# A change to a kernel

A Trainium2 kernel in raw Bass. Each change is traced through the code before it is run; then its result is given, and at the end why.

## The inputs

From the reference program:

~~~python
D_MODEL = 1024
BATCH = 1
SEQ = 512
DEPTH = 1
CHUNK = 64
SGU_BLOCK = 128
D_A = 1024
A_GROUPS = 8
A_GROUP_DIM = D_A // A_GROUPS
D_B = 1024
POOL_WINDOWS = (2, 4, 8, 16)
B_GROUPS = len(POOL_WINDOWS)
B_GROUP_DIM = D_B // B_GROUPS
D_C = 1024
CONV_WIDTH = 3
N_BRANCH = 3
SPLIT_SIZES = (D_A, D_A, D_A, D_B, D_B, D_C, D_C, D_C, D_C, N_BRANCH * D_MODEL)
N_IN = sum(SPLIT_SIZES)
SPLIT_OFFSETS = tuple(int(o) for o in np.cumsum(SPLIT_SIZES)[:-1])
RMS_EPS = 1e-6
LN_EPS = 1e-5
DEPTH_2 = 2
N_EVEN = (DEPTH_2 + 1) // 2
N_ODD = DEPTH_2 // 2
EPS = 1e-6
W_A = 1024
S5_GROUP = 16
S5_GROUPS = W_A // S5_GROUP
S5_STATE = 64
S5_DT_MIN = 1e-3
S5_DT_MAX = 1e-1
W_B = 1024
CONV_K = 31
EV_INNER = W_A + W_B
EV_IN = 2 * W_A + 3 * W_B
GLA_HEADS = 4
GLA_DV = 2048
GLA_DK = GLA_DV // 2
GLA_HK = GLA_DK // GLA_HEADS
GLA_HV = GLA_DV // GLA_HEADS
GLA_LOWRANK = 16
GLA_TAU = 16.0
GLA_CHUNK = 64
OD_IN = 2 * GLA_DK + 2 * GLA_DV + GLA_LOWRANK
_drawn_inputs = setup_inputs
def setup_inputs(seed=0):
    out = dict(first_inputs(seed))
    for name, value in second_inputs(seed + 1).items():
        if name != "x":
            out[name + "_2"] = value
    return out
def setup_inputs(seed=0):
    import zlib
    import numpy as np
    out = dict(_drawn_inputs(seed))
    spreads = {}
    factors = {'sgu_ln_g': 4.017,
     'sgu_ln_b': 8.0,
     'sgu_b': 3.22,
     'pool_b': 8.0,
     'conv_b': 8.0,
     's5_lambda_re_2': 200.0,
     's5_b_glu_2': 8.0,
     'conv_ln_b_2': 3.204,
     's5_lambda_im_2': 28.376,
     's5_log_dt_2': 30.528,
     's5_b_re_2': 38.88,
     's5_b_im_2': 39.656,
     's5_c_re_2': 39.024,
     's5_c_im_2': 38.84}
    for name, (base, spread) in spreads.items():
        noise = np.random.default_rng([zlib.crc32(name.encode()), seed]).standard_normal(out[name].shape)
        drawn = base * np.exp(spread * noise) if base else spread * noise
        out[name] = __import__('jax').numpy.asarray(drawn.astype(out[name].dtype))
    for name, factor in factors.items():
        out[name] = (out[name] * factor).astype(out[name].dtype)
    return out
~~~

## The kernel

This version passes the check below. Parts that the changes do not touch are left out, as marked.

~~~python
from contextlib import ExitStack
import numpy as np
import concourse.bass as bass
from concourse import mybir
F32 = mybir.dt.float32
F32R = mybir.dt.float32r
U32 = mybir.dt.uint32
ALU = mybir.AluOpType
ACT = mybir.ActivationFunctionType
P = 128
SEQ = 512
D = 1024
KT = D // P
TT = SEQ // P
# ... lines 15 to 31 left out
HEADS = 4
HK = 256
HV = 512
# ... lines 35 to 132 left out
V_AT, R_AT, QK_AT = 0, 4, 8
HST = 5
HSEQ_ACT, HSEQ_DVE = 6, 13
def out_at(last):
    return QK_AT if last else QK_AT + 4
def head_base(h):
    return h * HEAD_CHUNKS + (N_STATIC + 4)
def loaded(h, at, last=False):
    before = 16 * transfers(N_STATIC - RING) + 32
    return h * 80 + before + {V_AT: 16, R_AT: 32, QK_AT: 48 if last else 64, QK_AT + 4: 80}[at]
# ... lines 143 to 145 left out
class Order:
    def __init__(self, eng, sem):
        self.eng, self.sem, self.n, self.base = eng, sem, 0, 0
    def inc(self, instruction):
        instruction.then_inc(self.sem, 1)
        self.n += 1
        return self.n
    def wait(self, n=None):
        self.eng.wait_ge(self.sem, self.base + (self.n if n is None else n))
def three_branch_s5_gla_kernel(nc, a, out):
    ctx = ExitStack()
    with ctx:
# ... lines 158 to 178 left out
        YH = put("YH", "YH", [KT, SEQ], F32R)
        YL = put("YL", "YL", [KT, SEQ], F32R)
        ident = put("ident", "ident", [P])
# ... lines 182 to 185 left out
        CH = put("CH", "R1", [KT, PPAD + SEQ])
        U = put("U", "R2", [KT, SEQ])
        X = put("X", "R3", [TT, D])
        WIN = put("WIN", "R3", [3, PPAD + SEQ])
# ... lines 190 to 219 left out
        STAT = put("STAT", "SMALL", [4, 4], skip=272)
        BNA = put("BNA", "SMALL", [4, 2], skip=336)
        EPS = put("EPS", "SMALL", [2], skip=368)
# ... lines 223 to 235 left out
        XST = put("XST", "SMALL", [10, TT])
# ... lines 237 to 250 left out
        S = put("S", "YH", [2, PAIRS, NCH])
# ... lines 252 to 256 left out
        ET = put("ET", "R1", [2, SEQ], skip=12288)
# ... lines 258 to 261 left out
        KE = put("KE", "R4", [2, SEQ], skip=4096)
# ... lines 263 to 268 left out
        RR = put("RR", "R5", [4, SEQ], skip=8192)
# ... lines 270 to 276 left out
        OH = put("OH", "YH", [4, SEQ], F32R)
        OL = put("OL", "YH", [4, SEQ], F32R, skip=8192)
# ... lines 279 to 288 left out
        ON = put("ON", "YL", [TT, HV], skip=8192)
        KX = put("KX", "YL", [2, SEQ], skip=8192)
        QX = put("QX", "YL", [2, SEQ], F32R, skip=12288)
        PS = ctx.enter_context(nc.psum_tensor("PS", [P, 8, NC], F32))
# ... lines 293 to 299 left out
        w_hi, w_lo, weights_used = sem("w_hi"), sem("w_lo"), sem("weights_used")
# ... lines 301 to 333 left out
        e_abs, g_scan, e_q, e_ke, e_d, dec_in, qd_done, kx_done, qx_done = (sem(n) for n in (
            "e_abs", "g_scan", "e_q", "e_ke", "e_d", "dec_in", "qd_done", "kx_done", "qx_done"))
        lr_out, g_out, kt_out, sc_out, d_out, o_out, ot_out = (sem(n) for n in (
            "lr_out", "g_out", "kt_out", "sc_out", "d_out", "o_out", "ot_out"))
        qk_copied, v_copied, r_copied, kt_copied = (sem(n) for n in (
            "qk_copied", "v_copied", "r_copied", "kt_copied"))
        g_read, ats_copied, on_done, y2_add = (sem(n) for n in (
            "g_read", "ats_copied", "on_done", "y2_add"))
        o_sq, o_std, o_f, o_hi, o_lo, rr_in, st_done = (sem(n) for n in (
            "o_sq", "o_std", "o_f", "o_hi", "o_lo", "rr_in", "st_done"))
        y2_zero = sem("y2_zero")
# ... lines 345 to 349 left out
        halves_done, y2_half, yg_done = sem("halves_done"), sem("y2_half"), sem("yg_done")
        def col(name, kt, n=1):
# ... lines 352 to 371 left out
        A, B = [PS[:, 4 + m, :] for m in range(4)], [PS[:, m, :] for m in range(4)]
        def turned_x2(t):
            return PS[:, 2 * (t % 2):2 * (t % 2) + 2, :].rearrange("p b (k n) -> p (b k) n", n=P)
        def tile_of(x, t):
            return x[:, :, t * P:(t + 1) * P]
# ... lines 377 to 379 left out
        def _(sp):
# ... lines 381 to 394 left out
            def halves_out(dst, src, which):
                for g in range(2):
                    half = slice(64 * g, 64 * g + 64)
                    sp.dma_start(dst[half, :, half], src(half)).then_inc(which, 16)
            def chunk(n, src, first=False):
# ... lines 400 to 402 left out
                elif n >= RING:
                    sp.wait_ge(w_lo, n - RING + 1)
# ... lines 405 to 418 left out
            def section(name, src, col0, rows=D):
                n0 = chunks_before(name + ".0")
# ... lines 421 to 428 left out
                with sp.Fori(0, 2) as u:
                    for q in range(per):
                        slot = q % RING
                        sp.wait_ge(w_lo, u * per + (n0 + q - RING + 1))
# ... lines 433 to 519 left out
            def head_chunk(n, j, pieces):
                if summed(N_STATIC - 1) and n is N_STATIC and j < RING:
                    sp.wait_ge(w_neg, n + (j - RING + 1) - SUM_FROM)
                else:
                    sp.wait_ge(w_lo, n + (j - RING + 1))
# ... lines 525 to 529 left out
            def qk_in(n, h):
                for q in range(4):
                    head_chunk(n, q, [(0, HK, in_rows(q, h * HK, HK)), (HK, HK, in_rows(q, h * HK + HEADS * HK, HK))])
# ... lines 533 to 535 left out
            def values_in(n, h):
                for q in range(4):
                    head_chunk(n, V_AT + q, [(0, HV, in_rows(q, h * HV + 2 * HEADS * HK, HV))])
            values_in(N_STATIC, 0)
            gu_rows(0)
            def head(h, last, first=False):
# ... lines 542 to 546 left out
                for q in range(4):
                    head_chunk(n, R_AT + q, [(0, HV, in_rows(q, h * HV + (2 * HEADS * HK + HEADS * HV), HV))])
                if not last:
                    sp.wait_ge(g_out, h + 1)
                    gu_rows(h + 1)
                    qk_in(n + QK_AT, h + 1)
                for u in range(2):
                    for q in range(2):
                        head_chunk(n, out_at(last) + 2 * u + q,
                                   [(0, NC, od_out[bass.ds(h * HV + q * 2 * P, 2 * P), u * NC:(u + 1) * NC])])
            head(0, False, True)
# ... lines 558 to 564 stand in the diff
                sp.dma_start(tokens(out[0])[:, t, :], YO2[:, t, :]).then_inc(fin_out, 16)
            sp.wait_ge(fin_out, 16 * TT)
        @block.gpsimd
        def _(pool):
            seq = Order(pool, pool_seq)
            seq.inc(pool.memset(ident[:, :], 0.0))
            seq.inc(pool.memset(MJ8[:, :, :], 1.0))
            pool.memset(EPS[:, 0:1], RMS_EPS).then_inc(consts, 1)
            pool.memset(EPS[:, 1:2], LN_EPS).then_inc(consts, 1)
            seq.wait()
            pool.affine_select(out=ident[:, :], in_=ident[:, :], compare_op=ALU.not_equal, fill=1.0, base=0,
                               pattern=[[-1, P]], channel_multiplier=1).then_inc(consts, 1)
            seq.inc(pool.affine_select(out=MJ8[:, :, :], in_=MJ8[:, :, :], compare_op=ALU.is_ge, fill=0.0, base=0,
                                       pattern=[[-64, 2], [-16, 4]], channel_multiplier=1))
            seq.wait()
            seq.inc(pool.affine_select(out=MJ8[:, :, :], in_=MJ8[:, :, :], compare_op=ALU.is_ge, fill=0.0, base=15,
# ... lines 581 to 614 left out
            ts(l[K], l[K], ROUND, -1.0, ALU.subtract, ALU.mult)
# ... lines 616 to 754 left out
            pool.memset(MJ8[:, 0, 2:3], 0.0).then_inc(y2_add, 8)
            pool.wait_ge(xn2, 4)
            pool.memset(YO2[:, :, :], 0.0).then_inc(y2_zero, 1)
        @block.scalar
        def _(act):
# ... lines 760 to 765 left out
            def split(count=4):
                for n in range(state["chunk"], min(state["chunk"] + count, N_STATIC)):
# ... lines 768 to 770 left out
                    act.activation(WH[:, n % RING, :, :], WR[:, n % RING, :, :], ACT.Copy).then_inc(w_hi, 1)
                    if summed(n):
                        act.activation(WL[:, n % RING, :, :], WR[:, n % RING, :, :], ACT.Copy, scale=-1.0).then_inc(w_neg, 1)
                state["chunk"] = min(state["chunk"] + count, N_STATIC)
            def rms_tile(x, t, junk, sq, std):
                act.activation(junk, x, ACT.Square, accum_out=STAT[:, 0, t:t + 1]).then_inc(sq, 1)
                act.wait_ge(sq, t + 1)
                act.activation(STAT[:, 1, t:t + 1], STAT[:, 0, t:t + 1], ACT.Sqrt, scale=1.0 / D, bias=EPS[:, 0:1]).then_inc(std, 1)
            def load_sqrt(i=0):
                act.activation(BNA[:, i, 0:1], EPS[:, 0:1], ACT.Sqrt)
            def turned(job, kt0, vec):
                for m in range(4):
                    act.wait_ge(side_done, side_after(job, m + 1))
                    act.activation(HH[:, kt0 + m, :], bank(job, m), ACT.Copy, scale=col(vec, kt0 + m)).then_inc(h_hi, 1)
            def hsplit(n, j0, count, value):
                for j in range(j0, j0 + count):
                    act.wait_ge(w_loaded[j % RING], value)
                    act.wait_ge(weights_used, n + (j - RING + 1))
                    act.activation(WH[:, j % RING, :, :], WR[:, j % RING, :, :], ACT.Copy).then_inc(w_hi, 1)
# ... lines 790 to 811 left out
            def y_halves(ready, count, src, kts):
                for kt in kts:
                    act.wait_ge(ready, count(kt))
                    act.activation(YH[:, kt, :], src(kt), ACT.Copy).then_inc(y_hi, 1)
# ... lines 816 to 821 left out
            for i, n in enumerate((116, 128, 120)):
                act.activation(PRM[:, 128 * i:128 * i + n], bank("params", i)[:, 0:n], ACT.Copy).then_inc(banks_act, 1)
            act.activation(LS[:, 0:3, :].rearrange("p i r -> p (i r)"), bank("params", 3)[:, 0:96], ACT.Copy).then_inc(banks_act, 1)
            act.activation(DCOL[:, :], bank("params", 3)[:, 96:P], ACT.Copy).then_inc(banks_act, 1)
# ... lines 826 to 847 left out
            for i, (lags, sign) in enumerate(((GRE, 1.0), (GNI, -1.0))):
                for m in range(2):
                    for g in range(2):
                        half = slice(64 * g, 64 * g + 64)
                        src = bank("c_t", 2 * (i ^ g) + m).rearrange("p (r g q) -> p r g q", g=2, q=S5_GROUP)
                        act.activation(lags[half, 16 * m:16 * m + 16, 0, :], src[half, :, g, :], ACT.Copy, scale=sign).then_inc(banks_act, 1)
# ... lines 854 to 858 left out
            act.activation(STAT[:, 2, :], BNA[:, :, 1], ACT.Sqrt, bias=EPS[:, 1:2]).then_inc(v_std, 1)
# ... lines 860 to 862 left out
            for m in range(2):
                act.activation(SGWT[:, 4 * m:4 * m + 4, :], bank("sgu_t", m).rearrange("p (g i) -> p g i", g=4),
                               ACT.Copy).then_inc(banks_act, 1)
# ... lines 866 to 870 left out
            def wts_out(i):
                act.wait_ge(side_done, side_after(f"w_t.{i}"))
                for m in range(2):
                    act.activation(WTS[:, 0, 8 * i + 4 * m:8 * i + 4 * m + 4, :].rearrange("p r n -> p (r n)"),
                                   bank(f"w_t.{i}", m), ACT.Copy).then_inc(banks_act, 1)
# ... lines 876 to 882 left out
            for i in range(2):
# ... lines 884 to 886 left out
                for m in range(4):
                    half, r0 = slice(64 * (m % 2), 64 * (m % 2) + 64), 8 * (m // 2)
                    act.activation(KS[half, r0:r0 + 8, :, :], bank(f"k.{i}", m)[half, :].rearrange("p (r l q) -> p r l q", r=8, l=T4),
                                   ACT.Copy).then_inc(banks_act, 1)
# ... lines 891 to 937 left out
            for u in range(2):
                for kt in range(4 * u, 4 * u + 4):
                    act.wait_ge(m_acc, 8 + kt + 1)
                    act.activation(HH[:, kt, :], M[:, kt, :], ACT.Copy).then_inc(h_hi, 1)
# ... lines 942 to 944 left out
            def square(x, junk, row, t, sums):
                act.activation(junk, x, ACT.Square, accum_out=XST[:, row, t:t + 1]).then_inc(sums, 1)
# ... lines 947 to 953 left out
            act.activation(XST[:, 2, :], XST[:, 0, :], ACT.Copy, scale=1.0 / D, bias=RMS_EPS).then_inc(x_base, 1)
            for t in range(TT):
# ... lines 956 to 961 left out
                act.activation(XST[:, 6, t:t + 1], XST[:, 4, t:t + 1], ACT.Identity, scale=RMS_EPS / D,
                               bias=XST[:, 3, t:t + 1]).then_inc(x_left, 1)
# ... lines 964 to 967 left out
                act.activation(XST[:, 7, t:t + 1], XST[:, 5, t:t + 1], ACT.Sqrt, scale=1.0 / D,
                               bias=XST[:, 6, t:t + 1]).then_inc(std2, 1)
                act.activation(XST[:, 8, t:t + 1], XST[:, 4, t:t + 1], ACT.Sqrt, scale=1.0 / D,
                               bias=XST[:, 2, t:t + 1]).then_inc(std1, 1)
# ... lines 972 to 980 left out
            for u in range(2):
# ... lines 982 to 985 left out
                for j in range(T4):
                    act.activation(AS[:, u, :, j, :], bank(f"a_in.{u}", j).rearrange("p (g q) -> p g q", q=S5_GROUP),
                                   ACT.Copy).then_inc(banks_act, 1)
# ... lines 989 to 992 left out
            for i in range(4):
                act.wait_ge(side_done, side_after(f"s5_z.{i}"))
                for m in range(4):
                    r0 = 8 * i + 4 * (m % 2)
                    act.activation(S[:, m // 2, r0:r0 + 4, 1:NCH],
                                   bank(f"s5_z.{i}", m).rearrange("p (r c) -> p r c", c=NCH)[:, :, 0:NCH - 1],
                                   ACT.Copy).then_inc(banks_act, 1)
# ... lines 1000 to 1022 left out
            for i in range(2):
                for m in range(4):
                    act.wait_ge(side_done, side_after(f"y_t.{i}", m + 1))
                    act.activation(YH[:, 4 * i + m, :], bank(f"y_t.{i}", m), ACT.Copy).then_inc(y_hi, 1)
            def ya_halves(kts):
                for kt in kts:
                    act.wait_ge(tmp_free, 24 + kt + 1)
                    act.activation(chunked(HH[:, kt, :], True), YA[:, kt, :].rearrange("p (t c) -> p t c", t=T4), ACT.Copy).then_inc(h_hi, 1)
# ... lines 1031 to 1041 left out
            for kt in range(KT):
                act.wait_ge(z_cent, kt + 1)
                act.activation(SQ[:, kt, :], CP[:, kt, CPAD:], ACT.Square).then_inc(z_sq, 1)
# ... lines 1045 to 1047 left out
            act.activation(RS[:, :], bank("moments", 1), ACT.Sqrt, bias=EPS[:, 0:1]).then_inc(banks_act, 1)
            act.activation(BNA[:, 3, 0:1], EPS[:, 0:1], ACT.Silu)
            def z_silu(kts):
                for kt in kts:
                    act.wait_ge(z_norm, kt + 1)
                    act.activation(CP[:, kt, CPAD:], CP[:, kt, CPAD:], ACT.Silu, scale=col("ln_g2", kt),
                                   bias=col("ln_b2", kt)).then_inc(z_act, 1)
                    act.wait_ge(z_act, kt + 1)
                    act.activation(YH[:, kt, :], CP[:, kt, CPAD:], ACT.Copy).then_inc(y_hi, 1)
# ... lines 1057 to 1063 left out
            for u in range(2):
                if u:
                    split()
                for m in range(4):
                    kt = 4 * u + m
                    act.wait_ge(banks_dve, dve_after(f"pw.{u}", m + 1))
                    act.activation(HH[:, kt, :], BZ[:, kt, :], ACT.Copy).then_inc(h_hi, 1)
# ... lines 1071 to 1080 left out
            def x2_hi(t):
                act.wait_ge(x_turned, t + 1)
                act.activation(tile_of(HH, t), turned_x2(t), ACT.Copy).then_inc(h_hi, 1)
            def values_out(t):
# ... lines 1085 to 1088 left out
                act.activation(V2[:, t, :], A[t], ACT.Copy).then_inc(v_copied, 1)
# ... lines 1090 to 1106 left out
            act.activation(LWH[:, :, 0:LOWRANK], LWR[:, :, :], ACT.Copy).then_inc(lw_hi, 1)
            values_out(2)
            def qk_out(n, banks):
                act.wait_ge(weights_used, n)
                for m in range(4):
                    act.activation(QK[:, m, :], banks[m], ACT.Copy).then_inc(qk_copied, 1)
            junk = [ET[:, 0, :], ET[:, 1, :], KX[:, 0, :], KX[:, 1, :]]
            def head(h, last, first=False):
                n = head_base(h)
                seq.base, seq.n = h * HSEQ_ACT, 0
                if first:
                    hsplit(n, V_AT, 2, loaded(h, V_AT))
                    values_out(TT - 1)
                    hsplit(n, V_AT + 2, 2, loaded(h, V_AT))
                    act.wait_ge(gla_consts, 1)
                    act.wait_ge(lr_out, 1)
                    act.activation(LR[0:LOWRANK, :], B[0][0:LOWRANK, :], ACT.Copy).then_inc(lr_copied, 1)
                else:
                    hsplit(n, V_AT, 4, loaded(h, V_AT))
# ... lines 1126 to 1128 left out
                for m in range(2):
                    seq.wait(m + 1)
                    seq.inc(act.activation(ET[:, m, :], ET[:, m, :], ACT.Exp, scale=-1.0))
                for m in range(2):
                    seq.wait(m + 3)
                    act.activation(ET[:, m, :], ET[:, m, :], ACT.Ln, bias=1.0).then_inc(e_abs, 1)
                act.wait_ge(g_scan, h * 2 + 1)
                act.activation(ET[:, :, :], BC[:, :, :], ACT.Exp, scale=1.0 / GLA_TAU).then_inc(e_q, 1)
                act.activation(DEC[:, :, :], BC[:, :, :].rearrange("p k (c t) -> p k c t", t=CHUNK)[:, :, :, CHUNK - 1],
                               ACT.Exp, scale=1.0 / GLA_TAU).then_inc(dec_in, 1)
                if first:
                    hsplit(n, R_AT, 3, loaded(h, R_AT))
                    qk_out(n + 4, A)
                else:
                    hsplit(n, R_AT, 1, loaded(h, R_AT))
                act.wait_ge(qd_done, h + 1)
                act.activation(ET[:, :, :], BC[:, :, :], ACT.Exp, scale=-1.0 / GLA_TAU).then_inc(e_ke, 1)
                if not first:
                    hsplit(n, R_AT + 1, 2, loaded(h, R_AT))
                act.wait_ge(g_scan, h * 2 + 2)
                act.wait_ge(ke_done, h + 1)
                act.activation(ET[:, :, :], KX[:, :, :], ACT.Exp, scale=1.0 / GLA_TAU).then_inc(e_d, 1)
                hsplit(n, R_AT + 3, 1, loaded(h, R_AT))
                if not first:
                    act.wait_ge(weights_used, n + 4)
                    for m in range(4):
                        act.activation(V2[:, m, :], A[m], ACT.Copy).then_inc(v_copied, 1)
                seq.inc(act.activation(STAT[:, 2, 0:1], EPS[:, 0:1], ACT.Silu))
                hsplit(n, QK_AT, 3, loaded(h, QK_AT, last))
                act.wait_ge(weights_used, n + 8)
                for m in range(2):
                    act.activation(RR[:, m, :], B[m], ACT.Silu).then_inc(r_copied, 1)
                act.wait_ge(kt_out, h + 1)
                for m in range(2):
                    act.activation(KTK[:, 2 * m:2 * m + 2, :, :].rearrange("p t k n -> p (t k n)"),
                                   A[m], ACT.Copy).then_inc(kt_copied, 1)
                for m in range(2, 4):
                    act.activation(RR[:, m, :], B[m], ACT.Silu).then_inc(r_copied, 1)
                seq.wait(5)
                seq.inc(act.activation(STAT[:, 2, 0:1], EPS[:, 0:1], ACT.Sqrt))
                act.wait_ge(ats_copied, h * 5 + 5)
                act.activation(ATSH[:, :, :], ATS[:, :, :], ACT.Copy).then_inc(ats_hi, 1)
                def state_hi(t):
                    act.wait_ge(st_done, h * HST + (2 * t + 1))
                    if t == 2:
                        act.wait_ge(st_lo, h * 3 + 2)
# ... lines 1175 to 1199 stand in the diff
            head(0, False, True)
            with act.Fori(1, HEADS - 1) as h:
                head(h, False)
            head(HEADS - 1, True)
            for t in range(TT):
                for u in range(2):
                    act.wait_ge(y2_half, 2 * t + u + 1)
                    act.activation(JUNK2[:, u, :], YO2[:, t, u * NC:(u + 1) * NC], ACT.Square,
                                   accum_out=STAT[:, 2 * u, t:t + 1]).then_inc(sq5, 1)
                    if u == 0:
                        act.wait_ge(sq5, 3 * t + 1)
                        act.activation(STAT[:, 1, t:t + 1], STAT[:, 0, t:t + 1], ACT.Copy, scale=1.0 / D, bias=RMS_EPS).then_inc(sq5, 1)
                act.wait_ge(sq5, 3 * t + 3)
                act.activation(STAT[:, 0, t:t + 1], STAT[:, 2, t:t + 1], ACT.Sqrt, scale=1.0 / D,
                               bias=STAT[:, 1, t:t + 1]).then_inc(std5, 1)
        @block.vector
        def _(dve):
            seq = Order(dve, dve_seq)
            state = {"chunk": 0, "via": 0}
            def split(count=4):
                for n in range(state["chunk"], min(state["chunk"] + count, N_STATIC)):
# ... lines 1221 to 1224 left out
                    dve.tensor_tensor(WL[:, s, :, :], WR[:, s, :, :], WH[:, s, :, :].bitcast(F32),
                                      ALU.subtract).then_inc(w_lo, SUM_TO - SUM_FROM + 1 if n == SUM_TO else 1)
# ... lines 1227 to 1230 left out
            def tile_done(job, t, n0):
                if t < TT - 1:
                    dve.wait_ge(tiles_done, n0 + t + 1)
                else:
                    dve.wait_ge(weights_used, used_after(job))
            def rstd_tile(t):
                seq.inc(dve.reciprocal(STAT[:, 3, t:t + 1], STAT[:, 1, t:t + 1]))
                seq.wait()
            def turned(job, kt0, vec, version):
                for m in range(4):
                    kt = kt0 + m
                    dve.wait_ge(h_hi, 8 * version + kt + 1)
                    dve.scalar_tensor_tensor(HL[:, kt, :], bank(job, m), col(vec, kt), HH[:, kt, :].bitcast(F32),
                                             ALU.mult, ALU.subtract).then_inc(h_lo, 1)
            def hsplit(n, j0, count):
                for j in range(j0, j0 + count):
                    s = j % RING
                    dve.wait_ge(w_hi, n + (j + 1))
                    dve.tensor_tensor(WL[:, s, :, :], WR[:, s, :, :], WH[:, s, :, :].bitcast(F32),
                                      ALU.subtract).then_inc(w_lo, 1)
            def y_low(version, src, kts):
                for kt in kts:
                    dve.wait_ge(y_hi, 8 * version + kt + 1)
                    dve.tensor_tensor(YL[:, kt, :], src(kt), YH[:, kt, :].bitcast(F32), ALU.subtract).then_inc(y_lo, 1)
            def h_low(version, src, kts):
                for kt in kts:
                    dve.wait_ge(h_hi, 8 * version + kt + 1)
                    dve.tensor_tensor(HL[:, kt, :], src(kt), HH[:, kt, :].bitcast(F32), ALU.subtract).then_inc(h_lo, 1)
            def ya_low(kts):
                for kt in kts:
                    dve.wait_ge(h_hi, 24 + kt + 1)
                    dve.tensor_tensor(HL[:, kt, :].rearrange("p (c t) -> p c t", t=T4), chunked(YA[:, kt, :]),
                                      HH[:, kt, :].rearrange("p (c t) -> p c t", t=T4).bitcast(F32), ALU.subtract).then_inc(h_lo, 1)
# ... lines 1264 to 1270 left out
            for t in range(TT):
                dve.wait_ge(std0, t + 1)
                rstd_tile(t)
                dve.tensor_scalar(XN0[:, t, :], X[:, t, :], STAT[:, 3, t:t + 1], None, ALU.mult).then_inc(xn0, 1)
# ... lines 1275 to 1280 left out
            dve.reciprocal(LS[:, 18, :], LS[:, 17, :]).then_inc(lam_rec, 1)
# ... lines 1282 to 1350 left out
            def windows(k):
                w = POOL_WINDOWS[k]
                for kt in (2 * k, 2 * k + 1):
                    dve.wait_ge(banks_act, act_after(f"b_p.{kt // 4}", kt % 4 + 1))
                    src, step = CH[:, kt, :], 1
                    slot = 0
                    while step < w:
                        seq.inc(dve.tensor_tensor(WIN[:, slot, PPAD:], src[:, PPAD:], src[:, PPAD - step:PPAD - step + SEQ], ALU.add))
                        src, slot, step = WIN[:, slot, :], slot ^ 1, 2 * step
# ... lines 1360 to 1509 left out
            def recurrence():
# ... lines 1511 to 1516 left out
                for j in range(SEG_CH - 1):
# ... lines 1518 to 1530 left out
                    last = seq.inc(dve.tensor_tensor(nxt[:, 0:1], nxt[:, 0:1], w2[:, 1:2], ALU.add))
# ... lines 1532 to 1534 left out
                for g in range(1, SEG):
# ... lines 1536 to 1547 left out
                    last = seq.inc(dve.tensor_tensor(nxt[:, 0:1], nxt[:, 0:1], s2[:, 1:2], ALU.add))
# ... lines 1549 to 1601 left out
            for i in range(2):
                for m in range(4):
                    kt = 4 * i + m
                    dve.wait_ge(y_hi, 24 + kt + 1)
                    dve.tensor_tensor(YL[:, kt, :], bank(f"y_t.{i}", m), YH[:, kt, :].bitcast(F32), ALU.subtract).then_inc(y_lo, 1)
# ... lines 1607 to 1685 left out
            def x2_norm(t):
                dve.wait_ge(std4, t + 1)
                rstd_tile(t)
                dve.scalar_tensor_tensor(XN2[:, t, :], X1[:, t, :], STAT[:, 3, t:t + 1], GROW[:, :], ALU.mult, ALU.mult).then_inc(xn2, 1)
            def x2_lo(t):
                dve.wait_ge(h_hi, 40 + t + 1)
                dve.tensor_tensor(tile_of(HL, t), turned_x2(t), tile_of(HH, t).bitcast(F32), ALU.subtract).then_inc(h_lo, 1)
            def values_lo(t):
                dve.wait_ge(v_copied, t + 1)
                dve.tensor_tensor(V2L[:, t, :], A[t], V2[:, t, :].bitcast(F32), ALU.subtract).then_inc(v_lo, 1)
# ... lines 1696 to 1721 left out
            dve.tensor_tensor(LWL[:, :, 0:LOWRANK], LWR[:, :, :], LWH[:, :, 0:LOWRANK].bitcast(F32), ALU.subtract).then_inc(lw_lo, 1)
# ... lines 1723 to 1725 left out
            seq0 = seq.n
            def chunks4(v):
                return v.rearrange("p k (t c i) -> p k t c i", c=2, i=CHUNK)
            def head(h, last, first=False):
# ... lines 1730 to 1734 left out
                for m in range(2):
                    dve.wait_ge(e_abs, h * 2 + (m + 1))
                    dve.scalar_tensor_tensor(ET[:, m, :], B[m], 0.0, ET[:, m, :], ALU.min, ALU.subtract).then_inc(g_read, 1)
# ... lines 1738 to 1740 left out
                if first:
                    hsplit(n, R_AT, 3)
                dve.wait_ge(e_q, h + 1)
                dve.wait_ge(qk_copied, h * 4 + 4)
                dve.scalar_tensor_tensor(QD[:, :, :], QK[:, 0:2, :], float(HK) ** -0.5, ET[:, :, :], ALU.mult, ALU.mult).then_inc(qd_done, 1)
                if not first:
                    hsplit(n, R_AT, 1)
                dve.wait_ge(e_ke, h + 1)
                dve.tensor_tensor(KE[:, :, :], QK[:, 2:4, :], ET[:, :, :], ALU.mult).then_inc(ke_done, 1)
                dve.wait_ge(g_scan, h * 2 + 1)
                b4 = BC[:, :, :].rearrange("p k (c t) -> p (k c) t", t=CHUNK)
                dve.tensor_tensor(KX[:, :, :].rearrange("p k (c t) -> p (k c) t", t=CHUNK),
                                  b4[:, :, CHUNK - 1:CHUNK].to_broadcast([P, 2 * GCH, CHUNK]), b4, ALU.subtract).then_inc(g_scan, 1)
# ... lines 1754 to 1775 left out
                hsplit(n, R_AT + (3 if first else 1), 1 if first else 3)
                for m in range(0 if first else 4):
                    dve.wait_ge(v_copied, h * 4 + (m + 1))
                    dve.tensor_tensor(V2L[:, m, :], A[m], V2[:, m, :].bitcast(F32), ALU.subtract).then_inc(v_lo, 1)
                seq.wait(5)
                if last:
                    seq.inc(dve.memset(BNA[:, 0, 0:1], 0.0))
                    dve.memset(BNA[:, 1, 0:1], 0.0).then_inc(qx_done, 1)
                else:
                    seq.inc(dve.tensor_copy(QX[:, :, :], QXF[:, :, :]))
                    seq.wait(12)
                    dve.tensor_tensor(QXL[:, :, :], QXF[:, :, :], QX[:, :, :].bitcast(F32), ALU.subtract).then_inc(qx_done, 1)
                hsplit(n, QK_AT, 3)
                def scale_rr(m):
                    dve.wait_ge(r_copied, h * 4 + (m + 1))
                    dve.tensor_scalar(RR[:, m, :], RR[:, m, :], col("gla_norm_g", m), None, ALU.mult).then_inc(rr_in, 1)
                for m in range(2):
                    dve.wait_ge(kt_copied, h * 2 + (m + 1))
                    dve.tensor_tensor(KTKL[:, 2 * m:2 * m + 2, :, :].rearrange("p t k n -> p (t k n)"), A[m],
                                      KTK[:, 2 * m:2 * m + 2, :, :].rearrange("p t k n -> p (t k n)").bitcast(F32),
                                      ALU.subtract).then_inc(kt_lo, 1)
                dve.wait_ge(sc_out, h + 1)
                scale_rr(0)
                for t in range(TT):
                    dve.copy_predicated(ATS[:, t, :], CMASK[:, :].bitcast(U32), A[2][:, t * P:(t + 1) * P]).then_inc(ats_copied, 1)
# ... lines 1801 to 1806 stand in the diff
                    dve.wait_ge(d_out, h * 3 + (t + 1))
                    delta = PS[:, 2 * (t % 2):2 + 2 * (t % 2), :]
                    if t == 0:
                        dve.tensor_copy(ST[:, 0, :, :], delta).then_inc(st_done, 1)
                        return
                    dve.wait_ge(st_done, h * HST + (2 * t - 1))
                    if t == 2:
                        dve.wait_ge(o_out, h * 4 + 2) if last else dve.wait_ge(st_lo, h * 3 + 1)
                    for k in range(2):
                        dve.scalar_tensor_tensor(ST[:, t % 2, k, :], ST[:, (t - 1) % 2, k, :], DD[:, k, t:t + 1], delta[:, k, :],
                                                 ALU.mult, ALU.add).then_inc(st_done, 1)
                def state_lo(t):
                    hi, lo = state_halves(t)
                    dve.wait_ge(st_hi, h * 3 + (t + 1))
                    dve.tensor_tensor(lo, ST[:, t % 2, :, :], hi.bitcast(F32), ALU.subtract).then_inc(st_lo, 1)
# ... lines 1822 to 1835 stand in the diff
                    state_lo(2)
                    hsplit(n, QK_AT + 3, 1)
                dve.wait_ge(o_std, h + 1)
                seq.inc(dve.reciprocal(STAT[:, 3, :], STAT[:, 1, :]))
                seq.wait()
                for m in range(TT):
                    dve.tensor_scalar(ON[:, m, :], A[m], STAT[:, 3, m:m + 1], None, ALU.mult).then_inc(on_done, 1)
                if not last:
                    hsplit(n, out_at(last), 2)
                dve.wait_ge(rr_in, h * 4 + 4)
                for m in range(5):
                    if m < 4:
                        dve.wait_ge(ot_out, h * 4 + (m + 1))
                        dve.tensor_tensor(RR[:, m, :], A[m], RR[:, m, :], ALU.mult).then_inc(o_f, 1)
                    if m:
                        dve.wait_ge(o_hi, h * 4 + m)
                        dve.tensor_tensor(OL[:, m - 1, :], RR[:, m - 1, :], OH[:, m - 1, :].bitcast(F32), ALU.subtract).then_inc(o_lo, 1)
                if not last:
                    hsplit(n, out_at(last) + 2, 2)
                dve.wait_ge(y2_zero, 1)
                dve.wait_ge(y2_add, h * 8 + 8)
                for u in range(0 if last else 2):
                    if u:
                        hsplit(n, HEAD_CHUNKS + V_AT, 2)
                    dve.wait_ge(weights_used, n + (out_at(last) + 2 * (u + 1)))
                    for t in range(TT):
                        dve.tensor_tensor(YO2[:, t, u * NC:(u + 1) * NC], (A, B)[u][t], YO2[:, t, u * NC:(u + 1) * NC],
                                          ALU.add).then_inc(y2_add, 1)
                assert seq.n == HSEQ_DVE
            head(0, False, True)
# ... lines 1866 to 1872 stand in the diff
                                  ALU.add).then_inc(y2_half, 1)
            def weigh(t, u):
                dve.wait_ge(y2_half, 2 * t + u + 1)
                dve.tensor_tensor(YG2[:, t, u * NC:(u + 1) * NC], YO2[:, t, u * NC:(u + 1) * NC], PROW1[:, u * NC:(u + 1) * NC],
                                  ALU.mult).then_inc(yg_done, 1)
            def last_norm(t):
                dve.wait_ge(std5, t + 1)
                seq.inc(dve.reciprocal(STAT[:, 3, t:t + 1], STAT[:, 0, t:t + 1]))
                seq.wait()
                dve.wait_ge(yg_done, 2 * t + 2)
                dve.scalar_tensor_tensor(YO2[:, t, :], YG2[:, t, :], STAT[:, 3, t:t + 1], X1[:, t, :], ALU.mult, ALU.add).then_inc(fin, 1)
# ... lines 1884 to 1892 left out
        def _(pe):
# ... lines 1894 to 1917 left out
            def low_ready(n):
                if summed(n):
                    pe.wait_ge(w_summed[n % RING], 16 * transfers(n, SUM_FROM))
                else:
                    pe.wait_ge(w_lo, n + 1)
            def unit(n0, out_banks, acts, kt_ready, rows, tok=None, slot0=0, per=4, chunks=None, bank_ready=None,
                     by_tile=False, before_tile=None):
                if by_tile:
                    for m in range(4):
                        if before_tile:
                            before_tile(m)
                        for q in range(4):
                            if m == 0:
                                low_ready(n0 + q)
                            for kk in range(2):
                                kt = 2 * q + kk
                                if m == 0:
                                    kt_ready(kt)
                                for i, (wi, ai) in enumerate(halves):
                                    mm = pe.matmul(out_banks[m], tok(acts(kt)[ai], m), (WH, WL)[wi][:, q, kk, :],
# ... lines 1938 to 1964 left out
            def acts_of(hi, lo):
                return lambda kt: (hi[:, kt, :], lo[:, kt, :])
# ... lines 1967 to 2001 left out
            pe.transpose(bank("params", 3)[:, 0:P], PRL[:, :], ident[:, :]).then_inc(side_done, 1)
# ... lines 2003 to 2140 left out
            def turn_x2(t):
# ... lines 2142 to 2146 left out
                for kt in range(KT):
                    mm = pe.transpose(turned_x2(t)[:, kt, :], XN2[:, t, kt * P:(kt + 1) * P], ident[:, :])
# ... lines 2149 to 2153 left out
                pe.wait_ge(banks_dve, dve_after("ev_b.1", t + 1))
                pe.wait_ge(h_lo, 40 + t + 1)
            free("ev_b.1")
            unit(chunks_before("ev_b.1"), [bank("ev_b.1", m) for m in range(4)], H, nowait, True, tile, by_tile=True,
                 before_tile=lambda m: turn_x2(0) if m == TT - 1 else None)
            turn_x2(1)
            unit(N_STATIC, A, H, nowait, True, tile, by_tile=True, before_tile=first_values)
            pe.wait_ge(lw_lo, 1)
            for kt in range(KT):
                for i, (wi, ai) in enumerate(halves):
# ... lines 2164 to 2186 stand in the diff
                    unit(n + V_AT, A, H, nowait, False, chunks=(0,), bank_ready=lambda m: pe.wait_ge(v_lo, m + 1))
                    pe.wait_ge(lr_copied, 1)
                else:
                    unit(n + V_AT, A, H, nowait, True, tile, chunks=(0,), bank_ready=lambda m: pe.wait_ge(y2_add, h * 8 + (m + 1)))
                    pe.wait_ge(y2_add, h * 8 + 6)
                    pe.wait_ge(qk_copied, h * 4 + 2)
                pe.wait_ge(gu_in, h * 32 + 32)
                for m in range(2):
                    mm = pe.matmul(B[m], GU[0:LOWRANK + 1, m * P:(m + 1) * P], LR[0:LOWRANK + 1, :], start=True, stop=True)
                mm.then_inc(g_out, 1)
                if first:
                    unit(n + V_AT, A, H, nowait, False, chunks=(1, 2, 3))
                else:
                    unit(n + V_AT, A, H, nowait, True, tile, chunks=(1, 2, 3))
                    pe.wait_ge(qk_copied, h * 4 + 4)
                    pe.wait_ge(y2_add, h * 8 + 8)
# ... lines 2203 to 2205 left out
                if first:
                    pe.wait_ge(qk_copied, 4)
                pe.wait_ge(kx_done, h + 1)
                for t in range(TT):
                    for k in range(2):
                        mm = pe.transpose(A[t // 2][:, ((t % 2) * 2 + k) * P:((t % 2) * 2 + k + 1) * P],
                                          KX[:, k, t * P:(t + 1) * P], ident[:, :])
                mm.then_inc(kt_out, 1)
                for t in range(TT):
                    for k in range(2):
                        pe.matmul(A[2][:, t * P:(t + 1) * P], KE[:, k, t * P:(t + 1) * P], QD[:, k, t * P:(t + 1) * P],
                                  start=(k == 0), stop=(k == 1))
                for t in range(TT):
                    for k in range(2):
                        mm = pe.matmul(A[3][0:CHUNK, t * CHUNK:(t + 1) * CHUNK], KD1[:, k, t, :],
                                       QD[:, k, t * P + CHUNK:(t + 1) * P], start=(k == 0), stop=(k == 1))
                mm.then_inc(sc_out, 1)
# ... lines 2223 to 2231 left out
                def from_state(t):
                    for k in range(2):
                        q = slice(t * P, (t + 1) * P)
                        if last:
                            mm = pe.matmul(A[t], QXF[:, k, q], ST[:, (t - 1) % 2, k, :], start=False, stop=(k == 1),
                                           skip_group_check=True)
                        else:
                            hi, lo = state_halves(t - 1)
                            mm = product(A[t], (QX[:, k, q], QXL[:, k, q]), (hi[:, k, :], lo[:, k, :]), False, k == 1)
                    mm.then_inc(o_out, 1)
                pe.wait_ge(r_copied, h * 4 + 2)
                pe.wait_ge(kt_lo, h * 2 + 2)
                delta(0)
                pe.wait_ge(r_copied, h * 4 + 4)
                delta(1)
                pe.wait_ge(ats_lo, h + 1)
                for t in range(TT):
                    mm = product(A[t], (ATSH[:, t, :], ATSL[:, t, :]), (V2[:, t, :], V2L[:, t, :]), True, t == 0)
                    if t == 0:
                        mm.then_inc(o_out, 1)
                pe.wait_ge(st_done, h * HST + 1)
# ... lines 2253 to 2261 stand in the diff
                        from_state(t)
                    pe.wait_ge(st_done, h * HST + HST)
                    unit(n + QK_AT, B, H, nowait, False, chunks=(0,))
                    pe.wait_ge(st_lo, h * 3 + 3)
                    from_state(TT - 1)
                    unit(n + QK_AT, B, H, nowait, False, chunks=(1,))
                pe.wait_ge(on_done, h * 4 + 4)
                for m in range(4):
                    for t in range(TT):
                        mm = pe.transpose(A[m][:, t * P:(t + 1) * P], ON[:, t, m * P:(m + 1) * P], ident[:, :])
                    mm.then_inc(ot_out, 1)
                if not last:
# ... lines 2274 to 2284 stand in the diff
            head(0, False, True)
            with pe.Fori(1, HEADS - 1) as h:
                head(h, False)
            head(HEADS - 1, True)
def kernel(**inputs):
    import numpy as _np
    import concourse.bacc as _bacc
    from concourse import mybir as _mybir
    from concourse.bass_utils import run_bass_kernel_spmd as _run
    nc = _bacc.Bacc("TRN2", target_bir_lowering=False, num_devices=1)
# ... lines 2295 to 2303 left out
~~~

## The check

Each version is built for the chip and then run in the instruction-level simulator with its race detector on. The run must end, and the outputs must be finite and agree with the reference within bounds. A version can fail by a data race, a semaphore race, a deadlock, NaN or inf, wrong values, a read of memory that it has not written, or a refusal by the build. The simulator fills memory that was never written with NaN and refuses most reads of bytes that still belong to an earlier tile.

## Change 1, to the kernel above

~~~diff
--- before.py
+++ after.py
@@ -558,7 +558,8 @@
             with sp.Fori(1, HEADS - 1) as h:
                 head(h, False)
             head(HEADS - 1, True)
-            sp.wait_ge(ot_out, 4 * HEADS)
+            sp.wait_ge(sc_out, HEADS)
+            sp.wait_ge(qx_done, HEADS)
             sp.dma_start(PROW1[:, :], a["norm_post_2"][1:2, :].broadcast_to([P, D])).then_inc(prow1_in, 16)
             for t in range(TT):
                 sp.wait_ge(fin, t + 1)
@@ -1175,25 +1176,40 @@
                     act.activation(state_halves(t)[0], ST[:, t % 2, :, :], ACT.Copy).then_inc(st_hi, 1)
                 def square(m):
                     act.wait_ge(o_out, h * 4 + (m + 1))
-                    act.activation(junk[m], A[m], ACT.Square, accum_out=STAT[:, 0, m:m + 1]).then_inc(o_sq, 1)
+                    act.activation(KE[:, m - 2, :] if last and m > 1 else junk[m], A[m], ACT.Square, accum_out=STAT[:, 0, m:m + 1]).then_inc(o_sq, 1)
+                def out_hi(which):
+                    act.wait_ge(o_f, h * 4 + (which + 1))
+                    part = tile_of(OH, which), tile_of(RR, which)
+                    if not last:
+                        part = OH[:, which, :], RR[:, which, :]
+                    act.activation(part[0], part[1], ACT.Copy).then_inc(o_hi, 1)
                 if last:
                     hsplit(n, QK_AT + 3, 1, loaded(h, QK_AT, last))
-                    square(0)
-                else:
-                    state_hi(0)
-                    state_hi(1)
-                    square(0)
-                    state_hi(2)
-                    hsplit(n, QK_AT + 3, 1, loaded(h, QK_AT, last))
+                    def norm(t):
+                        square(t)
+                        act.wait_ge(o_sq, h * 4 + (t + 1))
+                        act.activation(STAT[:, 1, t:t + 1], STAT[:, 0, t:t + 1], ACT.Sqrt, scale=1.0 / HV,
+                                       bias=EPS[:, 0:1]).then_inc(o_std, 1)
+                    norm(0)
+                    norm(1)
+                    out_hi(0)
+                    norm(2)
+                    norm(3)
+                    for t in range(1, TT):
+                        out_hi(t)
+                    return
+                state_hi(0)
+                state_hi(1)
+                square(0)
+                state_hi(2)
+                hsplit(n, QK_AT + 3, 1, loaded(h, QK_AT, last))
                 for m in range(1, 4):
                     square(m)
                 act.wait_ge(o_sq, h * 4 + 4)
                 act.activation(STAT[:, 1, :], STAT[:, 0, :], ACT.Sqrt, scale=1.0 / HV, bias=EPS[:, 0:1]).then_inc(o_std, 1)
-                if not last:
-                    hsplit(n, out_at(last), 2, loaded(h, out_at(last)))
+                hsplit(n, out_at(last), 2, loaded(h, out_at(last)))
                 for m in range(4):
-                    act.wait_ge(o_f, h * 4 + (m + 1))
-                    act.activation(OH[:, m, :], RR[:, m, :], ACT.Copy).then_inc(o_hi, 1)
+                    out_hi(m)
                 if not last:
                     qk_out(n + 12, B)
                     hsplit(n, out_at(last) + 2, 2, loaded(h, out_at(last)))
@@ -1801,6 +1817,7 @@
                 dve.wait_ge(ats_copied, h * 5 + 4)
                 dve.tensor_copy(ATS[0:CHUNK, :, CHUNK:P],
                                 A[3][0:CHUNK, 0:TT * CHUNK].rearrange("p (t i) -> p t i", i=CHUNK)).then_inc(ats_copied, 1)
+                scale_rr(1)
                 dve.wait_ge(ats_hi, h + 1)
                 dve.tensor_tensor(ATSL[:, :, :], ATS[:, :, :], ATSH[:, :, :].bitcast(F32), ALU.subtract).then_inc(ats_lo, 1)
                 def state_new(t):
@@ -1822,14 +1839,40 @@
                 state_new(0)
                 state_new(1)
                 if last:
-                    for m in range(1, 4):
+                    for m in range(2, 4):
                         scale_rr(m)
+                    def norm(t):
+                        dve.wait_ge(o_std, h + t + 1)
+                        seq.inc(dve.reciprocal(STAT[:, 3, t:t + 1], STAT[:, 1, t:t + 1]))
+                        seq.wait()
+                        dve.tensor_scalar(ON[:, t, :], A[t], STAT[:, 3, t:t + 1], None, ALU.mult).then_inc(on_done, 1)
+                    def gated(t):
+                        dve.wait_ge(ot_out, h * 4 + (t + 1))
+                        dve.tensor_tensor(tile_of(RR, t), A[t].rearrange("p (m i) -> p m i", i=P), tile_of(RR, t), ALU.mult).then_inc(o_f, 1)
+                    def out_lo(t):
+                        dve.wait_ge(o_hi, h * 4 + (t + 1))
+                        dve.tensor_tensor(tile_of(OL, t), tile_of(RR, t), tile_of(OH, t).bitcast(F32), ALU.subtract).then_inc(o_lo, 1)
+                    norm(0)
+                    state_new(2)
+                    dve.wait_ge(rr_in, h * 4 + 4)
+                    gated(0)
+                    norm(1)
+                    out_lo(0)
                     hsplit(n, QK_AT + 3, 1)
-                    state_new(2)
+                    gated(1)
+                    norm(2)
+                    norm(3)
+                    out_lo(1)
+                    gated(2)
+                    gated(3)
+                    out_lo(2)
+                    out_lo(3)
+                    dve.wait_ge(y2_zero, 1)
+                    dve.wait_ge(y2_add, h * 8 + 8)
+                    return
                 else:
                     state_lo(0)
                     state_lo(1)
-                    scale_rr(1)
                     scale_rr(2)
                     state_new(2)
                     scale_rr(3)
@@ -1866,7 +1909,7 @@
             with dve.Fori(1, HEADS - 1) as h:
                 head(h, False)
             head(HEADS - 1, True)
-            seq.base, seq.n = 0, seq0 + HEADS * HSEQ_DVE
+            seq.base, seq.n = 0, seq.base + seq.n
             def last_add(t, u):
                 dve.wait_ge(halves_done, 2 * t + u + 1)
                 dve.tensor_tensor(YO2[:, t, u * NC:(u + 1) * NC], (B, A)[u][t], YO2[:, t, u * NC:(u + 1) * NC],
@@ -2164,23 +2207,14 @@
                     mm = pe.matmul(B[0], (LWH, LWL)[wi][:, kt, :], (HH, HL)[ai][:, kt, :],
                                    start=(kt == 0 and i == 0), stop=(kt == KT - 1 and i == 2))
             mm.then_inc(lr_out, 1)
-            def out_by_tile(n0, acts, kt_ready):
-                def step(t, u, kt):
+            def out_tile(n0, acts, t, u):
+                for kt in range(4):
+                    if t == 0 and kt % 2 == 0:
+                        pe.wait_ge(w_lo, n0 + (2 * u + kt // 2 + 1))
                     for i, (wi, ai) in enumerate(halves):
                         mm = pe.matmul((B, A)[u][t], tile(acts(kt)[ai], t), (WH, WL)[wi][:, 2 * u + kt // 2, kt % 2, :],
                                        start=(kt == 0 and i == 0), stop=(kt == 3 and i == 2))
-                    if kt == 3:
-                        mm.then_inc(halves_done, 1)
-                for kt in range(4):
-                    kt_ready(kt)
-                    for u in range(2):
-                        if kt % 2 == 0:
-                            pe.wait_ge(w_lo, n0 + (2 * u + kt // 2 + 1))
-                        step(0, u, kt)
-                for t in range(1, TT):
-                    for u in range(2):
-                        for kt in range(4):
-                            step(t, u, kt)
+                mm.then_inc(halves_done, 1)
             def head(h, last, first=False):
                 n = head_base(h)
                 if first:
@@ -2253,9 +2287,27 @@
                 delta(2)
                 pe.wait_ge(qx_done, h + 1)
                 if last:
+                    O = acts_of(OH, OL)
+                    def turn_out(t):
+                        pe.wait_ge(on_done, h * 4 + (t + 1))
+                        for m in range(4):
+                            mm = pe.transpose(A[t][:, m * P:(m + 1) * P], ON[:, t, m * P:(m + 1) * P], ident[:, :])
+                        mm.then_inc(ot_out, 1)
                     for t in range(1, TT):
                         pe.wait_ge(st_done, h * HST + (2 * t - 1))
                         from_state(t)
+                        if t == 1:
+                            turn_out(0)
+                    turn_out(1)
+                    pe.wait_ge(st_done, h * HST + HST)
+                    for t in range(TT):
+                        pe.wait_ge(o_lo, h * 4 + (t + 1))
+                        for u in range(2):
+                            out_tile(n + out_at(last), O, t, u)
+                            if t == u == 0:
+                                turn_out(2)
+                                turn_out(3)
+                    return
                 else:
                     for t in range(1, TT - 1):
                         pe.wait_ge(st_lo, h * 3 + t)
@@ -2274,11 +2326,7 @@
                     unit(n + QK_AT, B, H, nowait, False, chunks=(2, 3))
                 O = acts_of(OH, OL)
                 o_ready = lambda kt: pe.wait_ge(o_lo, h * 4 + (kt + 1))
-                free_b = None if last else lambda m: pe.wait_ge(qk_copied, h * 4 + (4 + m + 1))
-                if last:
-                    pe.wait_ge(st_done, h * HST + HST)
-                    out_by_tile(n + out_at(last), O, o_ready)
-                    return
+                free_b = lambda m: pe.wait_ge(qk_copied, h * 4 + (4 + m + 1))
                 unit(n + out_at(last), A, O, o_ready, True, tile, slot0=0, per=2,
                      bank_ready=lambda m: pe.wait_ge(o_f, h * 4 + (m + 1)))
                 unit(n + (out_at(last) + 2), B, O, nowait, True, tile, slot0=2, per=2, bank_ready=free_b)
~~~

### Trace

1. Hunks in order.
- SP: the `PROW1` load waits `sc_out` and `qx_done` at `HEADS` instead of `ot_out` at 16.
- ACT: squares 2 and 3 of the last head write `KE` instead of `KX`; new `out_hi`; the last head takes `norm` per token tile (`o_sq`, `o_std`), then returns.
- DVE: `scale_rr(1)` moves before the `ats_hi` wait in every head; the last head gets `norm`, `gated`, `out_lo` per tile, then returns.
- DVE: `seq.n` after the last head becomes `seq.base + seq.n`.
- PE: `out_by_tile` becomes `out_tile`; the last head gets `turn_out`, transposing into bank `A[t]`; the old tail for `last` goes.

2. `PROW1`. Which bytes does it share? Its `put` line is left out. `sc_out` at 4 says PE finished the last reads of `KE`, `KD1` and `QD` in the score matmuls. `qx_done` at 4 comes after `seq.wait(5)` on DVE. The pair fits a buffer read by scores and by the formation of `QXF`, such as `QD`; that placement is only an inference. An overlap with `KE` or `ON` would make the earlier load a race, and no printed line shows one. The place stays open.

3. Squares into `KE`. `ON` is `YL` from byte 8192 for 8192 bytes, and `KX` is 8192 to 12287 there, so `ON[:, 0, :]` and `ON[:, 1, :]` lie on `KX[:, 0, :]` and `KX[:, 1, :]`. With `norm(0)` on DVE now writing `ON` before `square(2)`, the old junk would destroy it; `KE` avoids this. Is `KE` still read? Its readers are the `A[2]` score matmuls, before `sc_out`. `square(2)` waits `o_out` at 15 (h=3), incremented by a later PE matmul; matmuls complete in program order, as the Trainium skill's tensor engine page states. `KE` was written by DVE before `ke_done`, which ACT waited. `KE[:, 0, :]` and `KE[:, 1, :]` are 512 wide, matching `A[m]`.

4. `ON` over `KX` and `QX`. The DVE reaches `norm(0)` after `kt_copied`, which follows `kt_out`, so the transposes of `KX` are done. ACT read `KX` for `e_d` earlier on the same chain. In the last head `QX` is not written, since two `BNA` memsets replace it, and `from_state` reads `QXF`. Head 2's reads of `QX` and of `ON` precede its `ot_out`, on which the DVE waited.

5. Counts for h=3. Each earlier head gives `o_std` one increment, so 3 come before; the last head gives 4 to 7 and DVE waits `h + t + 1` = 4, 5, 6, 7. `o_sq` reaches 13 to 16 and ACT waits `h * 4 + (t + 1)`. `ot_out` rises once per tile, 13 to 16; `gated(t)` waits the same. `on_done`, `o_f`, `o_hi` and `o_lo` each rise once per tile as well. Every increment has a single issuing engine, and each chained instruction is of the same engine in order.

6. DVE sequence. `wait(12)` after the `QX` copy and `HSEQ_DVE` = 13 show 12 increments before the reciprocal in a full head; the last head's two-branch swap puts one `seq.inc` memset in place of the copy, also 12. Four reciprocals give 16. The early `return` skips `assert seq.n == HSEQ_DVE`, which would have failed. Afterwards `seq.base + seq.n` carries the true total; with h the Python integer 3 it is a number. `last_norm` therefore waits for its own reciprocal. The line that sets the base at the head's start is left out.

7. Deadlock walk, last head. PE: product with `o_out` 13, delta 2, then `from_state(1)` needs `st_done` 16, giving `o_out` 14. Then `turn_out(0)` needs `on_done` 13. DVE: `state_new(0)`, `state_new(1)`, `scale_rr(2)`, `scale_rr(3)`, then `norm(0)` needs `o_std` 4, which ACT supplies from `o_out` 13. No cycle. DVE `state_new(2)` needs `o_out` 14, given before `turn_out(0)`. PE `from_state(2)` needs `st_done` 18; `state_new(0)` and `(1)` give 16 to 18. `from_state(3)` needs 20, met by `state_new(2)`.

8. Continuing: DVE `gated(0)` needs `ot_out` 13; `norm(1)` needs ACT `norm(1)`, which precedes `out_hi(0)`; `out_lo(0)` needs `o_hi` 13, whose `o_f` 13 is already issued. The PE does `turn_out(1)` after `on_done` 14. `out_tile(0, 0)` needs `o_lo` 13 and `w_lo` up to n0+2, both given. It then does `turn_out(2)`, which needs `on_done` 15: DVE passes `hsplit(n, QK_AT + 3, 1)`, `gated(1)` (`ot_out` 14), then `norm(2)`, fed by ACT after `out_hi(0)`. `turn_out(3)` likewise. `out_tile(0, 1)` waits n0+3 and n0+4; the fourth chunk was split before `gated(1)`. Tile 1 needs `o_lo` 14: `out_hi(1)` follows ACT `norm(3)`, satisfied by `o_out` 16. The last tiles follow. Nothing waits on itself.

9. PSUM. `turn_out(t)` overwrites `A[t]` after `on_done` for t, which follows the DVE read; ACT's square of that bank finished before `o_std`. A `first_mm` transpose clears bits only in its own bank, so the pending accumulations in `A[2]` and `A[3]` survive `turn_out(0)`. `out_tile(t, 1)` writes `A[t]` after `o_lo` for t, hence after `gated(t)`. For u=0 it writes `B[t]`, banks 0 to 3 of the deltas, whose last reader `state_new(2)` is covered by `st_done` 20. No two engines meet in a bank.

10. Layout. After `turn_out(t)`, `A[t]` holds feature rows, block m, token i; `rearrange("p (m i) -> p m i")` gives 128 by 4 by 128, equal to `tile_of(RR, t)`. `OH` and `OL` tiles have that shape too, and `out_tile` contracts kt 0 to 3 over them with weight slots `2 * u + kt // 2`. `gated` has one PSUM input. `halves_done` rises in (t, u) order, matching `2 * t + u + 1`.

11. `RR` and `scale_rr(1)`. It waits `r_copied` at h*4+2, made by ACT before its `kt_out` wait and thus before it waits `ats_copied` 5; the earlier place makes no cycle. `gated(0)` waits `rr_in` 16, the full set. Non-last heads still scale 1, 2, 3 once.

12. `OH` is now written while PE may run `from_state(2)` and `(3)`, which read `QXF` and `ST`. Do those share the `YH` bytes? Their `put` lines are left out. `V2`, `ATSH` and the operands of the delta matmuls were read before `from_state(1)`, so only `QXF` and `ST` matter. Open, with nothing printed against it. `ON[:, 2:4]` sits at `YL` byte 12288, where `QX` is, and `QX` is copied from `QXF`, so those two do not coincide.

13. Tail. ACT's later `STAT[:, 1, t]` writes follow `y2_half`, after DVE's reciprocals. The `y2_add` wait at 32 is 8 from the pool plus 24 from three heads.

14. Weighing: every visible count, bank and shape closes. The riskiest access is the early `out_hi(0)` write of `OH`, with the early `PROW1` load close behind; `act.wait_ge(o_f, h * 4 + (which + 1))` closes the former against every visible reader, and the pair `sc_out` and `qx_done` closes the latter if `PROW1` lies on the query buffer. The forecast is a pass, with a data race through hidden aliasing as the main alternative.

Verdict before the run: it passes the check (chance of passing: 73 in 100).

### Result

The version passed the check. It also gave the right result on a Trainium2 chip.

## Why change 1 passed

A near version failed with a data race:

~~~text
RaceCondition: Single-core race (core 0)
WRITE(KX_168) without proper synchronization with prior op READ(ON_167) which is PE instruction #7162, but this WRITE is only synchronized with PE instructions through #7161.
Prior Instruction I-13696 :  PE Matmult wait:S[on_done]>=14 out=[dt.float32@PS_set+2560:[[4096, 128], [1, 128]]] in=[dt.float32@ident_56_set:[[128, 128], [1, 128]], dt.float32@ON_167_set+512:[[2048, 128], [1, 128]]] start_tensor_calc=True stop_tensor_calc=True is_transpose=True tile_size=(128, 128) tile_position=(0, 0) 
[cut]
~~~

From that version to this one:

~~~diff
--- before.py
+++ after.py
@@ -1177,5 +1177,5 @@
                 def square(m):
                     act.wait_ge(o_out, h * 4 + (m + 1))
-                    act.activation(junk[m], A[m], ACT.Square, accum_out=STAT[:, 0, m:m + 1]).then_inc(o_sq, 1)
+                    act.activation(KE[:, m - 2, :] if last and m > 1 else junk[m], A[m], ACT.Square, accum_out=STAT[:, 0, m:m + 1]).then_inc(o_sq, 1)
                 def out_hi(which):
                     act.wait_ge(o_f, h * 4 + (which + 1))
~~~

The easiest break was the scratch output of the last head's squares. `junk[2]` and `junk[3]` are `KX[:, 0, :]` and `KX[:, 1, :]`, and the `put` lines place these on `ON[:, 0, :]` and `ON[:, 1, :]`. Before the change, and still in the other heads, one `o_std` increment came after all four squares, so every `ON` write followed them. The per-tile `norm` removes that order.

The line `act.activation(KE[:, m - 2, :] if last and m > 1 else junk[m], ...` keeps it right. The visible readers of `KE` are the `A[2]` score matmuls, issued before the product and `from_state` matmuls that raise `o_out`. The Trainium skill's tensor engine page says matmuls complete in program order.

The near version kept `junk[m]`. Its message pairs a `KX` write with a transpose that waits `on_done` at 14 and reads `ON` at element 512, into PSUM element 2560, bank 5: the first transpose of `turn_out(1)`. The write is likely `square(3)`: it waits only `o_out` at 16, raised by `from_state(3)`, which stands just before `turn_out(1)`. The message agrees: the write is synchronized through #7161, the read is #7162.

The deciding rule, from code and message, is that a write over an aliased buffer must be ordered after its reader. This version passed in the simulator and, separately, on a chip.

The trace in hindsight. The forecast was right. Step 3 decided it: it saw that the squares' scratch lies on `ON` and that `KE` is already read.

Step 3 is false at "before `square(2)`, the old junk would destroy it". `square(2)` waits `o_out` at 15, raised by `from_state(2)` after `turn_out(0)`, so tile 0 was already read. The exposed pair is `square(3)` on `KX[:, 1, :]` and `turn_out(1)` on `ON[:, 1, :]`.

Step 2 guessed where `PROW1` lies, and step 12 left the bytes of `QXF` and `ST` open. The passing run reports no race there, though it does not print the placements. Step 14 ranked the `OH` write riskiest, and the near version failed on the `KX` write instead.

To carry over. When a per-batch stage is split per tile so that a later stage starts earlier, check every throwaway output still being written by the earlier stage against the aliased bytes of the later stage's buffers, tile by tile.
